# A change to a kernel

A Trainium2 kernel in Tile. Each change is traced through the code before it is run; then its result is given, and at the end why.

## The inputs

From the reference program:

~~~python
D_MODEL = 1024
BATCH = 1
SEQ = 1024
DEPTH = 2
N_MIXERS = 2
N_LRU = (DEPTH + 1) // 2
N_FOX = DEPTH // 2
D_RNN = D_MODEL
LRU_BLOCKS = 16
LRU_BLOCK_DIM = D_RNN // LRU_BLOCKS
CONV_WIDTH = 4
LRU_C = 8.0
N_HEADS = 16
HEAD_DIM = D_MODEL // N_HEADS
Q_BLOCK = 128
D_FF = 4 * D_MODEL
EPS = 1e-6
NEG_INF = -1e30
kernel_name = "hawk_fox_interleaved_trunk"
_drawn_inputs = setup_inputs
def setup_inputs(seed: int = 0) -> dict:
    key = jax.random.key(seed)
    ks = jax.random.split(key, 20)
    f32 = jnp.float32
    nrm = lambda k, shape, fan_in: jax.random.normal(k, shape, f32) * (fan_in ** -0.5)
    a0 = jax.random.uniform(ks[12], (N_LRU, D_RNN), f32, minval=0.9, maxval=0.999)
    return {
        "x": jax.random.normal(ks[0], (BATCH, SEQ, D_MODEL), f32),
        "mix_norm": 1.0 + 0.02 * jax.random.normal(ks[1], (DEPTH, D_MODEL), f32),
        "mlp_norm": 1.0 + 0.02 * jax.random.normal(ks[2], (DEPTH, D_MODEL), f32),
        "mlp_w1": nrm(ks[3], (DEPTH, D_MODEL, D_FF), D_MODEL),
        "mlp_w2": nrm(ks[4], (DEPTH, D_FF, D_MODEL), D_FF),
        "lru_w_in": nrm(ks[5], (N_LRU, D_MODEL, 2 * D_RNN), D_MODEL),
        "lru_conv_w": nrm(ks[6], (N_LRU, CONV_WIDTH, D_RNN), CONV_WIDTH),
        "lru_conv_b": 0.02 * jax.random.normal(ks[7], (N_LRU, D_RNN), f32),
        "lru_w_r": nrm(ks[8], (N_LRU, LRU_BLOCKS, LRU_BLOCK_DIM, LRU_BLOCK_DIM), LRU_BLOCK_DIM),
        "lru_b_r": 0.1 * jax.random.normal(ks[9], (N_LRU, LRU_BLOCKS, LRU_BLOCK_DIM), f32),
        "lru_w_i": nrm(ks[10], (N_LRU, LRU_BLOCKS, LRU_BLOCK_DIM, LRU_BLOCK_DIM), LRU_BLOCK_DIM),
        "lru_b_i": 0.1 * jax.random.normal(ks[11], (N_LRU, LRU_BLOCKS, LRU_BLOCK_DIM), f32),
        "lru_lambda": jnp.log(a0) - jnp.log1p(-a0),
        "lru_w_out": nrm(ks[13], (N_LRU, D_RNN, D_MODEL), D_RNN),
        "fox_w_in": nrm(ks[14], (N_FOX, D_MODEL, 3 * D_MODEL + N_HEADS), D_MODEL),
        "fox_b_f": jax.random.uniform(ks[15], (N_FOX, N_HEADS), f32, minval=1.0, maxval=6.0),
        "fox_q_gain": 1.0 + 0.02 * jax.random.normal(ks[16], (N_FOX, HEAD_DIM), f32),
        "fox_k_gain": 1.0 + 0.02 * jax.random.normal(ks[17], (N_FOX, HEAD_DIM), f32),
        "fox_w_out": nrm(ks[18], (N_FOX, D_MODEL, D_MODEL), D_MODEL),
    }
def setup_inputs(seed=0):
    import zlib
    import numpy as np
    out = dict(_drawn_inputs(seed))
    spreads = {}
    factors = {'mix_norm': 4.195,
     'lru_b_r': 5.683,
     'lru_b_i': 3.745,
     'fox_q_gain': 8.0,
     'fox_k_gain': 8.0,
     'mlp_norm': 3.873}
    for name, (base, spread) in spreads.items():
        noise = np.random.default_rng([zlib.crc32(name.encode()), seed]).standard_normal(out[name].shape)
        drawn = base * np.exp(spread * noise) if base else spread * noise
        out[name] = __import__('jax').numpy.asarray(drawn.astype(out[name].dtype))
    for name, factor in factors.items():
        out[name] = (out[name] * factor).astype(out[name].dtype)
    return out
~~~

## The kernel

This version passes the check below. Parts that the changes do not touch are left out, as marked.

~~~python
# ... lines 1 to 4 stand in the diff
from concourse.masks import make_identity
from concourse._compat import with_exitstack
F32 = mybir.dt.float32
F32R = mybir.dt.float32r
AF = mybir.ActivationFunctionType
ALU = mybir.AluOpType
PSUM = bass.MemoryType.PSUM
DRAM = bass.MemoryType.DRAM
P = 128
# ... lines 14 to 17 left out
def tile_trunk(
    ctx: ExitStack,
# ... lines 20 to 34 left out
    fox_w_in: bass.AP,
# ... lines 36 to 40 left out
):
    nc = tc.nc
    S = x.shape[1]
    D = x.shape[2]
    FF = mlp_w1.shape[2]
    NH = fox_b_f.shape[1]
    HD = D // NH
    HPT = P // HD
    KT = D // P
    TT = S // P
    H = S // 2
    HB = H // P
    NCH = FF // D
    HALVES = (slice(0, H), slice(H, S))
    const = ctx.enter_context(tc.tile_pool(name="const", bufs=1))
    dram = ctx.enter_context(tc.tile_pool(name="dram", bufs=1, space=DRAM))
    def scope(name, side=None):
        return tc.tile_pool(name=name, bufs=1, side=side, reuse_waits="tile")
    now = {}
    psum = ctx.enter_context(tc.tile_pool(name="psum", bufs=1, space=PSUM))
    BANKS = {"pj": (0, 1), "sc": (2, 3), "tp": (4, 5), "mn": (6,), "pv": (7,),
             "out": (0, 1, 2, 3, 6, 7, 4, 5)}
    taken = {}
    def bank(tag):
        if isinstance(tag, str):
# ... lines 66 to 75 stand in the diff
    ones_h = const.tile([P, P], F32R, name="ones_h")
    pcol = const.tile([P, 2 * P], F32, name="pcol")
    sp8 = const.tile([P, 2, KT], F32, name="sp8")
    eps = const.tile([P, 1], F32, name="eps")
    nc.gpsimd.memset(eps, EPS)
    rho = const.tile([P, S], F32, name="rho")
    unit = const.tile([P, 1], F32, name="unit")
    nc.gpsimd.memset(unit, 1.0)
# ... lines 84 to 109 stand in the diff
    def pair_tiles(pool, tag):
        return [
            (
                pool.tile([P, S], F32R, tag=f"{tag}h{k}", name=f"{tag}h{k}"),
                pool.tile([P, S], F32R, tag=f"{tag}l{k}", name=f"{tag}l{k}"),
            )
            for k in range(KT)
        ]
    def gain_split(dst, src, g, sl):
        xh, xl = dst
        nc.scalar.activation(xh[:, sl], src, AF.Identity, scale=g)
        nc.vector.scalar_tensor_tensor(
            xl[:, sl], src, g, xh[:, sl].bitcast(F32), ALU.mult, ALU.subtract
        )
    def sumsq_add(ssq, src, first, hf, tmp):
        acc = ssq[:, HALVES[hf]]
        if first:
            nc.scalar.activation(acc, src, AF.Square)
        else:
            sq = tmp("sq")
            nc.scalar.activation(sq, src, AF.Square)
            nc.gpsimd.tensor_tensor(acc, acc, sq, ALU.add)
    def rsqrt(dst, v, bias, tmp, table):
        t = tmp("rs")
        with tc.issue_after(table):
            nc.scalar.activation(t, v, AF.Ln, bias=bias)
            nc.scalar.activation(dst, t, AF.Exp, scale=-0.5)
        t = tmp("rs")
        nc.scalar.activation(t, dst, AF.Square)
        nc.vector.scalar_tensor_tensor(t, v, bias, t, ALU.add, ALU.mult)
        nc.vector.tensor_scalar(t, t, -0.5, 1.5, ALU.mult, ALU.add)
        nc.vector.tensor_tensor(dst, dst, t, ALU.mult)
    def ln_exp_table():
        return tc.keep_in_program_order(
            nc.scalar.preload_act_table_set("natural_log_exp_and_others")
        )
    def mean_bcast(sq, ones, tmp, tag="mn"):
# ... lines 147 to 159 stand in the diff
            tag = share.get(name, name)
            return pool.tile([P, H], dt, tag=tag, name=f"t_{name}", bufs=bufs.get(tag, 1))
        return tmp
# ... lines 163 to 170 stand in the diff
        tmp = temps(st, sq=2)
        xt = []
        def load_x(hf):
            for t in range(hf * HB, (hf + 1) * HB):
                xt.append(st.tile([P, D], F32, name=f"xt{t}"))
                nc.sync.dma_start(xt[t], x[0, t * P:(t + 1) * P, :])
        prows = []
        for i in range(2):
            prows.append(st.tile([P, P], F32, name=f"prow{i}"))
            nc.vector.memset(prows[i], 0.0)
        n_rows = [0, 0]
        def rows(i, name, *aps):
            cols[name] = i * P + n_rows[i]
            c0 = 0
            for ap in aps:
                n, w = ap.shape
                nc.scalar.dma_start(prows[i][n_rows[i]:n_rows[i] + n, c0:c0 + w], ap)
                c0 += w
            n_rows[i] += n
        def to_columns(i):
            ps = bank("mn")
# ... lines 192 to 199 left out
        first_w = [load_w(lru_w_in[0], 0, c0) for c0 in (D, 0)]
        load_x(1)
        rows(1, "mlp", mlp_norm.rearrange("l (k p) -> (l k) p", p=P))
# ... lines 203 to 210 left out
        nc.vector.memset(cst[:, 0, :], 1.0 / D)
        nc.vector.memset(cst[:, 1, :], 0.0)
        for j in range(HPT):
            hs_ = slice(j * HD, (j + 1) * HD)
            nc.vector.memset(cst[hs_, 1, hs_], 1.0 / HD)
        nc.vector.tensor_copy(ones_d, cst[:, 0, :])
        nc.vector.tensor_copy(ones_h, cst[:, 1, :])
        def lru_rates():
            lam = pcol[:, cols["lam"]:cols["lam"] + KT]
            s1 = st.tile([P, KT], F32, name="s1")
            s2 = st.tile([P, KT], F32, name="s2")
            s3 = st.tile([P, KT], F32, name="s3")
            s4 = st.tile([P, KT], F32, name="s4")
            nc.vector.scalar_tensor_tensor(s1, lam, -1.0, lam, ALU.mult, ALU.min)
            nc.scalar.activation(s1, s1, AF.Sigmoid)
            nc.vector.tensor_scalar(s2, s1, -1.0, 2.0, ALU.mult, ALU.add)
            nc.vector.reciprocal(s2, s2)
            nc.vector.tensor_tensor(s2, s2, s1, ALU.mult)
            nc.vector.tensor_tensor(s3, s2, s2, ALU.mult)
            n_terms = 10
            nc.vector.memset(s4, 2.0 / (2 * n_terms - 1))
            for j in range(n_terms - 2, -1, -1):
                nc.vector.tensor_tensor(s4, s4, s3, ALU.mult)
                nc.vector.tensor_scalar(s4, s4, 1.0, 2.0 / (2 * j + 1), ALU.mult, ALU.add)
            nc.vector.tensor_tensor(s4, s4, s2, ALU.mult)
            nc.vector.tensor_scalar(s1, lam, -1.0, 0.0, ALU.mult, ALU.max)
            nc.vector.tensor_tensor(s4, s4, s1, ALU.add)
            nc.vector.tensor_scalar(sp8[:, 0, :], s4, 8.0, None, ALU.mult)
            nc.vector.tensor_scalar(sp8[:, 1, :], s4, -8.0, None, ALU.mult)
        ssq = st.tile([P, S], F32, name="ssq")
        for hf in range(2):
            sl = HALVES[hf]
            xk = []
            for k in range(KT):
                ps = bank(("tp", "sc", "pv", "tp", "sc")[k % 5])
# ... lines 246 to 250 left out
                gain_split(acts[k], ps, col("mix", k), sl)
                xk.append(st.tile([P, H], F32, tag="xk", name="xk", bufs=2 * KT))
                nc.vector.tensor_copy(xk[k], ps)
                sumsq_add(ssq, xk[k], k == 0, hf, tmp)
                nc.sync.dma_start(x_sp[k][:, sl], xk[k])
            norm_rho(ssq, hf, tmp)
            if hf == 0:
                to_columns(1)
                lru_rates()
        for v, r0 in ((1.0, 0), (-1.0, 4)):
            rows_v = st.tile([NH, 2, S], F32, tag="pm", name="pm", bufs=2)
            nc.gpsimd.memset(rows_v, v)
# ... lines 263 to 283 stand in the diff
            nc.vector.tensor_tensor(t, a, b, ALU.subtract)
            return t
        yield "p1", x11
        yield "p2", x21
        t1 = made(x12, x11)
        yield "p5", t1
        t2 = made(x22, t1)
        yield "p6", t2
        yield "p7", made(x22, x12)
        yield "p3", x22
        yield "p4", made(x21, t2)
    def strassen(nd, load, right, evict, sp, n_s, behind=None):
# ... lines 296 to 310 stand in the diff
                return s2
            if p in ("p5", "p7"):
                return kept[u][0 if p == "p5" else 2]
            if p == "p3":
                a12 = raw(12, u)
                nc.vector.tensor_tensor(a12, a12, kept[u][1], ALU.subtract)
                return a12
            return raw({"p1": 11, "p2": 12, "p4": 22}[p], u)
        def new_banks(n):
            n_sets = 8 // nd
            s = (sets[0] + min(n, n_sets - 1)) % n_sets
            return [bank(s * nd + q) for q in range(nd)]
        banks = {}
        for p in PRODUCTS:
            if p in ("p1", "p2", "p5"):
                banks[p] = new_banks(("p1", "p2", "p5").index(p))
            else:
                banks[p] = banks["p5" if p == "p3" else "p1"]
            fresh = p in ("p1", "p2", "p5")
            for u in range(nu):
                src = left(p, u)
                w = weight_unit(src)
                for ii in range(ni):
                    i = u * ni + ii
                    x = right(p, i)
                    for q in range(nd):
                        c = (ii * nd + q) * P
                        wh, wl = w[:, 0, c:c + P], w[:, 1, c:c + P]
                        ps = banks[p][q]
                        go = dict(skip_group_check=not fresh)
                        nc.tensor.matmul(ps, wh, x[:, 0], start=fresh and i == 0, stop=False, **go)
                        nc.tensor.matmul(ps, wl, x[:, 0], start=False, stop=False, **go)
                        nc.tensor.matmul(ps, wh, x[:, 1], start=False, stop=i == NP - 1, **go)
# ... lines 344 to 347 left out
        sets[0] += min(3, 8 // nd - 1)
    def mixer_out(name, w2d, ys, g0, close):
        tu = ops_st.enter_context(scope(f"tu_{name}"))
        units = {
            p: [
                tu.tile([P, 2, H], F32R, name=f"u{p}{i}") if i < NP - 1 or p == "p1" else None
                for i in range(NP)
# ... lines 355 to 357 left out
        ssq = rho
        order = [i + a * NP for i in range(NP) for a in range(2)]
        ND = 3
        with scope(f"tp_{name}") as tp:
            tmp = temps(tp)
            xs, begun, last = {}, {}, None
            def prepare(i):
                for (a, hf), xd in xs.items():
                    nc.scalar.activation(
                        xd, xd, AF.Identity, scale=col("mlp", g0 + i + a * NP)
                    )
                new = lambda: tp.tile([P, H], F32, tag="t", name="t", bufs=3)
# ... lines 370 to 396 stand in the diff
                if n >= ND:
                    begin(d)
                a, i = divmod(d, NP)
                for hf in range(2):
# ... lines 401 to 407 stand in the diff
                    xs[a, hf] = xd
                if n % 2:
                    if i == NP - 1:
                        close()
                        last = ops_st.enter_context(scope(f"tv_{name}", "right"))
# ... lines 413 to 419 stand in the diff
            def norm():
                for hf in range(2):
                    norm_rho(rho, hf, lambda n, dt=F32: hp.tile(
                        [P, H], dt, tag="t", name=f"t_{n}", bufs=6), hf)
            for g in range(FF // (4 * P)):
                held, h = {}, {}
                def load(blk, u):
                    nh, kh = blk // 10 - 1, blk % 10 - 1
                    r, c = (kh * NP + 2 * u) * P, (4 * g + 2 * nh) * P
                    return w1[r:r + 2 * P, c:c + 2 * P].rearrange("(i p) n -> p i n", p=P)
                def store(p, q, t):
                    nc.sync.dma_start(hid[2 * g + q][PRODUCTS.index(p)], t)
                def hidden(key, q, c, hf):
                    t = hp.tile([P, H], F32, tag="h", name="h", bufs=8)
                    nc.vector.scalar_tensor_tensor(
                        t, c, 0.0, rho[:, HALVES[hf]], ALU.max, ALU.mult
# ... lines 436 to 438 left out
                def evict(p, q, ps):
                    if p in ("p1", "p6", "p5"):
                        held[p, q] = t = hp.tile([P, H], F32, tag="cp", name="cp", bufs=6)
                        nc.scalar.copy(t, ps)
# ... lines 443 to 445 left out
                    else:
                        t = held[{"p2": "p1", "p7": "p5", "p3": "p6"}[p], q]
                        nc.vector.tensor_tensor(t, ps, t, ALU.add)
                        hidden({"p2": 11, "p7": 22, "p3": 12}[p], q, t, p != "p2")
                    if p == "p4":
                        new = lambda: hp.tile([P, H], F32, tag="t", name="t", bufs=6)
                        for o, src in operand_sums(new, *(h[k, q] for k in (11, 12, 21, 22))):
                            store(o, q, src)
                strassen(2, load, lambda p, i: units[p][i], evict, sp, 2, None if g else norm)
        ops_st.close()
        between()
        with scope(f"t{layer}") as tp, scope(f"x{layer}") as xp, scope(f"q{layer}") as sp2:
            xs = [xp.tile([P, S], F32, name=f"x{d}") for d in range(KT)]
            sets[0] = 0
# ... lines 460 to 466 stand in the diff
                    j = NP * ch + u
                    r = (4 * (j // 2) + 2 * kh + j % 2) * P
                    return w2[r:r + P, nh * H:(nh + 1) * H].rearrange("(i p) n -> p i n", p=P)
# ... lines 470 to 476 stand in the diff
                    for n, hf, done in {
                        "p1": ((0, 0, False),), "p2": ((0, 0, True),), "p6": ((0, 1, False),),
                        "p5": ((1, 1, False),), "p7": ((1, 1, True),), "p3": ((0, 1, True),),
                        "p4": ((1, 0, True),),
                    }[p]:
                        d = q + n * NP
                        xd = xs[d][:, HALVES[hf]]
# ... lines 484 to 491 stand in the diff
        with scope("lru") as lp:
            def tmp(name, dt=F32):
                return lp.tile([P, S], dt, tag=name, name=f"l_{name}", bufs=1 + (name == "g"))
            graws = []
            for i in range(2):
                graws.append(lp.tile([P, 2, P], F32, name=f"graw{i}"))
                nc.gpsimd.memset(graws[i], 0.0)
            def gates(c, xc, xch, xcl, g, gh, gl):
                rg, ig = (tmp(bias) for bias in ("br", "bi"))
                for gi, (gt, bias) in enumerate(((rg, "br"), (ig, "bi"))):
                    for sl in HALVES:
                        ps = bank("tp")
# ... lines 504 to 510 left out
                a2 = tmp("a2")
                nc.scalar.activation(a2, rg, AF.Square)
                nc.vector.scalar_tensor_tensor(th, a2, 1.0, th, ALU.add, ALU.mult)
                nc.scalar.activation(th, th, AF.Sqrt)
                nc.gpsimd.tensor_tensor(ig, ig, xc, ALU.mult)
                nc.vector.tensor_tensor(ig, ig, th, ALU.mult)
                hs = tmp("hs")
                nc.vector.tensor_tensor_scan(hs, rg, ig, 0.0, ALU.mult, ALU.add)
                nc.vector.tensor_tensor(g, g, hs, ALU.mult)
                split_to(ys[c][0], ys[c][1], g)
            conv = None
            for c in range(KT):
                wx = load_w(lru_w_in[0], 0, D + c * P) if c else first_w[0]
                graw = graws[c % 2]
                for gi, gw in enumerate((lru_w_r, lru_w_i)):
                    for j in range(HPT):
                        js = slice(j * HD, (j + 1) * HD)
                        nc.sync.dma_start(graw[js, gi, js], gw[0, c * HPT + j])
                wg = load_w(lru_w_in[0], 0, c * P) if c else first_w[1]
                xp = lp.tile([P, 3 + S], F32, tag="xp", name="xp", bufs=1)
                nc.gpsimd.memset(xp[:, 0:3], 0.0)
                for hf in range(2):
                    ps = bank("pj")
                    project(ps, wx, acts, hf)
                    nc.vector.tensor_tensor(
                        xp[:, 3 + hf * H:3 + (hf + 1) * H], ps, rho[:, HALVES[hf]], ALU.mult
# ... lines 537 to 543 left out
                nc.vector.tensor_scalar(
                    xc, xp[:, 0:S], col("cw", c), col("cb", c), ALU.mult, ALU.add
                )
                for j in range(1, 4):
                    nc.vector.scalar_tensor_tensor(
                        xc, xp[:, j:j + S], col("cw", j * KT + c), xc, ALU.mult, ALU.add
# ... lines 550 to 552 left out
                g = tmp("g")
                for hf in range(2):
                    ps = bank("sc")
                    project(ps, wg, acts, hf)
                    nc.vector.tensor_tensor(g[:, HALVES[hf]], ps, rho[:, HALVES[hf]], ALU.mult)
                nc.scalar.activation(g, g, AF.Gelu_apprx_tanh)
# ... lines 559 to 566 stand in the diff
    def operands():
        now["a"] = a_st.enter_context(scope("a1", "right"))
        acts2.extend(pair_tiles(now["a"], "a"))
    def fin0(p, d, hf, xd, tmp):
        sl = HALVES[hf]
        gain_split(acts2[d], xd, col("mix", KT + d), sl)
# ... lines 573 to 583 stand in the diff
        mask = fp.tile([P, H], F32, name="mask")
        nc.gpsimd.memset(mask, 0.0)
        nc.gpsimd.affine_select(
            out=mask[:, H - P:], in_=mask[:, H - P:], compare_op=ALU.is_ge, fill=NEG,
            base=0, pattern=[[-1, P]], channel_multiplier=1,
        )
        gqk = fp.tile([P, 1], F32, name="gqk")
        nc.vector.tensor_copy(gqk, col("qkg"))
        nc.vector.tensor_scalar(gqk[:HD], gqk[:HD], HD ** -0.5, None, ALU.mult)
        table = ln_exp_table().ins
        def head_norm(ps, gain, hf):
            n = tmp("hn")
# ... lines 596 to 624 stand in the diff
                )
                nc.scalar.copy(k1[HD:, sl], n[HD:])
                nc.vector.tensor_tensor(
                    k1[:HD, sl], n[HD:], k1[HD:, sl].bitcast(F32), ALU.subtract
# ... lines 629 to 635 stand in the diff
            def half(hf):
                sl = HALVES[hf]
                ps = bank("pj")
                project(ps, w, acts2, hf)
                vn = tmp("sq")
                nc.vector.tensor_tensor(vn, ps, rho[:, sl], ALU.mult)
                pt = bank("mn")
                for b in range(HB):
                    nc.tensor.transpose(
                        pt[:, b * P:(b + 1) * P], vn[:, b * P:(b + 1) * P], ident
                    )
                src = pt.rearrange("p (b j d) -> p b j d", b=HB, j=HPT)
                for j in range(HPT):
                    vs = V[j][:, hf * HB:(hf + 1) * HB]
                    split_to(vs[:, :, 0, :], vs[:, :, 1, :], src[:, :, j, :])
            return V, half
        def softmax_rows(head, i):
            q1, q2, k1, k2 = head
            w = (i + 1) * P
            qs = slice(i * P, (i + 1) * P)
            E = fp.tile([P, S], F32, tag="E", name="E", bufs=4)
            mx = None
            cuts = [0, w] if w <= H else [0, min(H, w - 2 * P), w]
            for c0, c1 in zip(cuts, cuts[1:]):
                n = c1 - c0
                nn = max(n, 2 * P)
                ps = bank("sc")
                ks = slice(c0, c0 + nn)
                nc.tensor.matmul(ps[:, :nn], q1[:, qs], k1[:, ks], start=True, stop=False)
                nc.tensor.matmul(ps[:, :nn], q2[:, qs], k2[:, ks], start=False, stop=True)
                mc = fp.tile([P, 1], F32, tag="mx", name="mx", bufs=8)
                nc.vector.tensor_tensor_reduce(
                    E[:, c0:c1], ps[:, :n],
                    mask[:, H - n:] if c1 == w else zero.to_broadcast([P, n]),
                    -1.0, BIG if mx is None else mx, ALU.add, ALU.min, mc,
                )
                mx = mc
            den = fp.tile([P, 1], F32, tag="den", name="den", bufs=8)
            with tc.issue_after(table):
                nc.scalar.activation(
                    E[:, :w], E[:, :w], AF.Exp, bias=mx, scale=-1.0, accum_out=den
                )
            rden = fp.tile([P, 1], F32, tag="rden", name="rden", bufs=8)
            nc.vector.reciprocal(rden, den)
            nc.gpsimd.tensor_scalar(E[:, :w], E[:, :w], rden, 1.0, ALU.mult, ALU.mult)
            return E
        def transpose_rows(Es, b2, skip):
            pth = fp.tile([P, 2, 2, P], F32R, tag="pth", name="pth", bufs=PT_BUFS)
            ptl = fp.tile([P, 2, 2, P], F32R, tag="ptl", name="ptl", bufs=PT_BUFS)
            pt = bank("tp")
            for n, (bo, u) in enumerate(((1, 0), (1, 1), (0, 0), (0, 1))):
# ... lines 687 to 691 left out
            c0 = P if skip else 0
# ... lines 693 to 697 left out
            split_to(fh[:, c0:], fl[:, c0:], pt[:, c0:])
            return pth, ptl
        def weigh_values(po, V, pt, b2, first, last):
            for n, bo in enumerate((1, 0)):
                vb = V[:, 2 * b2 + bo].rearrange("p a d -> p (a d)")
                for m, src in enumerate(pt):
                    nc.tensor.matmul(
                        po[:, :2 * P], vb, src[:, n].rearrange("p u q -> p (u q)"),
                        start=first and n == 0 and m == 0, stop=last and n == 1 and m == 1,
                    )
        def put_out(h, g, po):
            lo = fp.tile([HD, 2 * P], F32, tag="lo", name="lo", bufs=2)
            nc.scalar.copy(lo, po[HD:, :2 * P])
            o = fp.tile([HD, 2 * P], F32, tag="o", name="o", bufs=2)
            nc.vector.tensor_tensor(o, po[:HD, :2 * P], lo, ALU.add)
            nc.sync.dma_start(
                o_sp[h // HPT, (h % HPT) * HD:(h % HPT + 1) * HD, g * 2 * P:(g + 1) * 2 * P], o
            )
        os_ = pair_tiles(now["a"], "a")
        def load_out(p):
            for sl in HALVES:
                o = tmp("hn")
                nc.sync.dma_start(o, o_sp[p][:, sl])
                split_to(os_[p][0][:, sl], os_[p][1][:, sl], o)
        heads, vals = {}, {}
        halves = {}
        def decay_rows(h):
# ... lines 725 to 757 stand in the diff
            lf = row("lf")[:NH]
            nc.vector.scalar_tensor_tensor(lf, z, -1.0, z, ALU.mult, ALU.min)
            sig = nc.scalar.activation(lf, lf, AF.Sigmoid)
            with tc.issue_after(sig.ins):
                nc.scalar.activation(lf, lf, AF.Ln, scale=-1.0, bias=1.0)
            t = ln_exp_table().ins
            nc.vector.scalar_tensor_tensor(z, z, 0.0, lf, ALU.min, ALU.add)
            nc.vector.tensor_tensor_scan(
                lf, unit[:NH].to_broadcast([NH, S]), z, 0.0, ALU.mult, ALU.add
            )
            chi, clo = row("chi", F32R)[:NH], row("clo", F32R)[:NH]
            split_to(chi, clo, lf)
            nc.sync.dma_start(c_sp[:, 2], chi.bitcast(F32))
            nc.sync.dma_start(c_sp[:, 3], clo.bitcast(F32))
            return t
        def prepare(h, step):
# ... lines 774 to 785 stand in the diff
                        vals[p], halves["v"] = values(p)
                    halves["v"](hf)
        groups = [(h, g) for h in range(NH) for g in range(TT // 2)]
        rows_of = {}
        def scores(i):
            if i < len(groups):
                h, g = groups[i]
                rows_of[i] = [softmax_rows(heads[h], 2 * g + u) for u in range(2)]
        waiting = None
        def finish(w):
            if w is not None:
                h, g, b2, po, pt = w
# ... lines 798 to 817 stand in the diff
                    load_out(p)
            scores(i + 1)
            Es = rows_of.pop(i)
            po = bank("pv")
            for b2 in range(g + 1):
                pt = transpose_rows(Es, b2, b2 == g)
                finish(waiting)
# ... lines 825 to 831 stand in the diff
        late.append((d, hf, xd))
        if p not in ("p3", "p4"):
            return
        while late:
            d, hf, xd = late.pop(0)
            ps = bank(d % 4)
            for b in range(HB):
                nc.tensor.transpose(ps[:, b * P:(b + 1) * P], xd[:, b * P:(b + 1) * P], ident)
            y = tmp("sq")
            nc.scalar.copy(y, ps)
            nc.sync.dma_start(
# ... lines 843 to 849 stand in the diff
    "fox_b_f", "fox_q_gain", "fox_k_gain", "fox_w_out",
]
def kernel(**inputs):
    import numpy as _np
    import concourse.bacc as _bacc
    import concourse.tile as _tile
    from concourse import mybir as _mybir
    from concourse.bass_utils import run_bass_kernel_spmd as _run
    nc = _bacc.Bacc("TRN2", target_bir_lowering=False, num_devices=1)
    arrays, args = {}, []
    for name in _INS:
        a = _np.ascontiguousarray(inputs[name])
        arrays[f"in_{name}_dram"] = a
        args.append(
            nc.dram_tensor(
                f"in_{name}_dram", a.shape, _mybir.dt.from_np(a.dtype), kind="ExternalInput"
            ).ap()
        )
    shape = tuple(inputs["x"].shape)
    args.append(nc.dram_tensor("out_0_dram", shape, F32, kind="ExternalOutput").ap())
# ... lines 870 to 873 left out
~~~

## The check

Each version is built for the chip and then run in the instruction-level simulator with its race detector on. The run must end, and the outputs must be finite and agree with the reference within bounds. A version can fail by a data race, a semaphore race, a deadlock, NaN or inf, wrong values, a read of memory that it has not written, or a refusal by the build. The simulator fills memory that was never written with NaN and refuses most reads of bytes that still belong to an earlier tile. Tile gives a tile its slot at its first write; tiles of one tag take their slots in the order in which the code first writes them, while other ready work may be reordered; a deadlock over slots is found when the kernel is built.

## Change 1, to the kernel above

~~~diff
--- before.py
+++ after.py
@@ -1,4 +1,4 @@
-from contextlib import ExitStack, contextmanager
+from contextlib import ExitStack
 import concourse.bass as bass
 import concourse.tile as tile
 from concourse import mybir
@@ -66,10 +66,6 @@
             n = taken[tag] = taken.get(tag, -1) + 1
             tag = BANKS[tag][n % len(BANKS[tag])]
         return psum.tile([P, H], F32, tag=f"b{tag}", name=f"ps_b{tag}", bufs=1)
-    @contextmanager
-    def weights(name):
-        with scope(f"w_{name}") as now["w"]:
-            yield
     ident = const.tile([P, P], F32, name="ident")
     make_identity(nc, ident)
     ones_d = const.tile([P, P], F32R, name="ones_d")
@@ -84,26 +80,46 @@
     x_sp = dram.tile([KT, P, S], F32, name="x_sp")
     o_sp = dram.tile([KT, P, S], F32, name="o_sp")
     c_sp = dram.tile([NH, 6, S], F32, name="c_sp")
-    def split_w(raw):
-        wh = now["w"].tile([P, KT, P], F32R, tag="wh", name="wh", bufs=2)
-        wl = now["w"].tile([P, KT, P], F32R, tag="wl", name="wl", bufs=2)
-        nc.scalar.copy(wh, raw)
-        nc.gpsimd.tensor_tensor(wl, raw, wh.bitcast(F32), ALU.subtract)
-        return wh, wl
-    def load_w(w2d, r0, c0):
-        raw = now["w"].tile([P, KT, P], F32, tag="raw", name="raw", bufs=2)
-        nc.sync.dma_start(
-            raw, w2d[r0:r0 + D, c0:c0 + P].rearrange("(k p) n -> p k n", p=P)
-        )
-        return split_w(raw)
-    def project(ps, w, acts, hf):
-        wh, wl = w
-        sl = HALVES[hf]
-        n = len(acts)
-        for k, (xh, xl) in enumerate(acts):
-            nc.tensor.matmul(ps, wh[:, k, :], xh[:, sl], start=k == 0, stop=False)
-            nc.tensor.matmul(ps, wl[:, k, :], xh[:, sl], start=False, stop=False)
-            nc.tensor.matmul(ps, wh[:, k, :], xl[:, sl], start=False, stop=k == n - 1)
+    turn = [0]
+    def raw_unit(src, pool=None, bufs=4):
+        t = (pool or wpool).tile([P, H], F32, tag="raw", name="wraw", bufs=bufs)
+        nc.sync.dma_start(t.rearrange("p (i n) -> p i n", n=src.shape[2]), src)
+        return t
+    def split_unit(src, hl, sub=None):
+        nc.scalar.copy(hl[:, 0], src)
+        (sub or nc.vector).tensor_tensor(hl[:, 1], src, hl[:, 0].bitcast(F32), ALU.subtract)
+        return hl
+    def weight_unit(src, shared=True):
+        turn[0] += 1
+        eng = nc.vector if shared and turn[0] % 7 in (1, 3, 5) else nc.gpsimd
+        hl = wpool.tile([P, 2, H], F32R, tag="whl", name="whl", bufs=4)
+        return split_unit(src, hl, eng)
+    def load_w(w2d, r0, *c0s, shared=False):
+        n = P // len(c0s)
+        ws = []
+        for u in range(2):
+            r = r0 + u * KT // 2 * P
+            if len(c0s) == 1:
+                t = raw_unit(
+                    w2d[r:r + H, c0s[0]:c0s[0] + P].rearrange("(k p) n -> p k n", p=P)
+                )
+            else:
+                t = wpool.tile([P, H], F32, tag="raw", name="wraw", bufs=4)
+                for j, c0 in enumerate(c0s):
+                    nc.sync.dma_start(
+                        t.rearrange("p (k j n) -> p k j n", j=len(c0s), n=n)[:, :, j],
+                        w2d[r:r + H, c0:c0 + n].rearrange("(k p) n -> p k n", p=P),
+                    )
+            ws.append(weight_unit(t, shared))
+        return ws
+    def project(ps, ws, acts, hf, ks=range(KT)):
+        for k in ks:
+            w, c = ws[k // (KT // 2)], k % (KT // 2) * P
+            wh, wl = w[:, 0, c:c + P], w[:, 1, c:c + P]
+            xh, xl = (a[:, HALVES[hf]] for a in acts[k])
+            nc.tensor.matmul(ps, wh, xh, start=k == 0, stop=False)
+            nc.tensor.matmul(ps, wl, xh, start=False, stop=False)
+            nc.tensor.matmul(ps, wh, xl, start=False, stop=k == KT - 1)
     def split_to(hi, lo, src):
         nc.scalar.copy(hi, src)
         nc.vector.tensor_tensor(lo, src, hi.bitcast(F32), ALU.subtract)
@@ -147,13 +163,15 @@
         sh = tmp("sh", F32R)
         sl = tmp("sl", F32R)
         split_to(sh, sl, sq)
-        ps = bank(tag)
-        nc.tensor.matmul(ps, ones, sh, start=True, stop=False)
-        nc.tensor.matmul(ps, ones, sl, start=False, stop=True)
-        return ps
+        def sums():
+            ps = bank(tag)
+            tc.keep_in_program_order(nc.tensor.matmul(ps, ones, sh, start=True, stop=False))
+            nc.tensor.matmul(ps, ones, sl, start=False, stop=True)
+            return ps
+        return sums
     def norm_rho(ssq, hf, tmp, tag="mn"):
         sl = HALVES[hf]
-        ps = mean_bcast(ssq[:, sl], ones_d, tmp, tag)
+        ps = mean_bcast(ssq[:, sl], ones_d, tmp, tag)()
         rsqrt(rho[:, sl], ps, eps, tmp, ln_exp_table().ins)
     def temps(pool, share={}, **bufs):
         def tmp(name, dt=F32):
@@ -163,8 +181,8 @@
     cols = {}
     nc.scalar.preload_act_table_set("natural_log_exp_and_others")
     ops_st = ctx.enter_context(ExitStack())
+    wpool = ctx.enter_context(scope("w"))
     first_st = ctx.enter_context(ExitStack())
-    first_st.enter_context(weights("first"))
     apool = first_st.enter_context(scope("a0"))
     acts = pair_tiles(apool, "a")
     with scope("start") as st:
@@ -263,21 +281,7 @@
             nc.scalar.dma_start(c_sp[:, r0:r0 + 2], rows_v)
     PRODUCTS = ("p1", "p2", "p6", "p5", "p7", "p3", "p4")
     NP = KT // 2
-    turn, sets = [0], [0]
-    def split_unit(pool, tag, bufs, src, sub=None, hl=None):
-        if hl is None:
-            hl = pool.tile([P, 2, H], F32R, tag=tag, name=tag, bufs=bufs)
-        nc.scalar.copy(hl[:, 0], src)
-        (sub or nc.vector).tensor_tensor(hl[:, 1], src, hl[:, 0].bitcast(F32), ALU.subtract)
-        return hl
-    def raw_unit(src):
-        t = now["w"].tile([P, H], F32, tag="raw", name="wraw", bufs=6)
-        nc.sync.dma_start(t.rearrange("p (i n) -> p i n", n=src.shape[2]), src)
-        return t
-    def weight_unit(src):
-        turn[0] += 1
-        eng = nc.gpsimd if turn[0] % 7 in (0, 2, 4, 6) else nc.vector
-        return split_unit(now["w"], "whl", 5, src, eng)
+    sets = [0]
     def operand_sums(tile, x11, x12, x21, x22):
         def made(a, b):
             t = tile()
@@ -296,15 +300,15 @@
         ni = 4 // nd
         nu = NP // ni
         kept = {}
-        def raw(blk, u):
-            return raw_unit(load(blk, u))
+        def raw(blk, u, *where):
+            return raw_unit(load(blk, u), *where)
         def total(tag, a, b, op):
             t = sp.tile([P, H], F32, tag=tag, name=tag, bufs=n_s)
             nc.vector.tensor_tensor(t, a, b, op)
             return t
         def left(p, u):
             if p == "p6":
-                a21, a22, a11 = raw(21, u), raw(22, u), raw(11, u)
+                a21, a22, a11 = (raw(blk, u, sp, 4) for blk in (21, 22, 11))
                 s1 = total("s1", a21, a22, ALU.add)
                 s2 = total("s2", s1, a11, ALU.subtract)
                 kept[u] = s1, s2, total("s3", a11, a21, ALU.subtract)
@@ -370,27 +374,13 @@
                 for p, src in operand_sums(new, xs[0, 0], xs[0, 1], xs[1, 0], xs[1, 1]):
                     if units[p][i] is None:
                         units[p][i] = last.tile([P, 2, H], F32R, name=f"u{p}{i}")
-                    split_unit(None, None, None, src, hl=units[p][i])
+                    split_unit(src, units[p][i])
             def begin(d):
-                ws = []
-                for u in range(2):
-                    r = u * NP * P
-                    ws.append(weight_unit(raw_unit(
-                        w2d[r:r + NP * P, d * P:(d + 1) * P].rearrange("(k p) n -> p k n", p=P)
-                    )))
+                ws = load_w(w2d, 0, d * P, shared=True)
                 ps = [bank("out") for hf in range(2)]
                 begun[d] = ws, ps
                 for hf in range(2):
-                    out_part(d, hf, range(KT - 1))
-            def out_part(d, hf, ks):
-                ws, ps = begun[d]
-                for k in ks:
-                    w, c = ws[k // NP], k % NP * P
-                    wh, wl = w[:, 0, c:c + P], w[:, 1, c:c + P]
-                    yh, yl = (y[:, HALVES[hf]] for y in ys[k])
-                    nc.tensor.matmul(ps[hf], wh, yh, start=k == 0, stop=False)
-                    nc.tensor.matmul(ps[hf], wl, yh, start=False, stop=False)
-                    nc.tensor.matmul(ps[hf], wh, yl, start=False, stop=k == KT - 1)
+                    project(ps[hf], ws, ys, hf, range(KT - 1))
             for d in order[:ND]:
                 begin(d)
             for n, d in enumerate(order):
@@ -401,7 +391,7 @@
                     sl = HALVES[hf]
                     xd = tp.tile([P, H], F32, tag="x", name="x", bufs=4)
                     nc.sync.dma_start(xd, x_sp[d][:, sl])
-                    out_part(d, hf, [KT - 1])
+                    project(begun[d][1][hf], begun[d][0], ys, hf, [KT - 1])
                     nc.vector.tensor_tensor(xd, begun[d][1][hf], xd, ALU.add)
                     nc.sync.dma_start(x_sp[d][:, sl], xd)
                     sumsq_add(ssq, xd, d == 0, hf, tmp)
@@ -413,7 +403,7 @@
                     prepare(i)
         return units
     hid = [dram.tile([7, P, H], F32, name=f"hid{j}") for j in range(FF // (2 * P))]
-    def mlp(layer, units, final, between, after):
+    def mlp(layer, units, final, between):
         w1, w2 = mlp_w1[layer], mlp_w2[layer]
         with scope(f"s{layer}") as sp, scope(f"h{layer}") as hp:
             sets[0] = 1
@@ -460,7 +450,7 @@
             def load_x(n, hf):
                 for d in range(n * NP, (n + 1) * NP):
                     nc.sync.dma_start(xs[d][:, HALVES[hf]], x_sp[d][:, HALVES[hf]])
-            tmp = temps(xp, {"sh": "sq", "sl": "sq", "rs": "sq"}, sq=3)
+            tmp = temps(xp, sq=3)
             for ch in range(NCH):
                 def load(blk, u):
                     nh, kh = blk // 10 - 1, blk % 10 - 1
@@ -470,7 +460,7 @@
                 def right(p, i):
                     t = tp.tile([P, H], F32, tag="traw", name="traw", bufs=6)
                     nc.sync.dma_start(t, hid[NP * ch + i][PRODUCTS.index(p)])
-                    return split_unit(tp, "thl", 6, t)
+                    return split_unit(t, tp.tile([P, 2, H], F32R, tag="thl", name="thl", bufs=6))
                 def evict(p, q, ps):
                     if ch == q == 0 and p in ("p1", "p2", "p6", "p7"):
                         load_x(*{"p1": (0, 0), "p2": (0, 1), "p6": (1, 1), "p7": (1, 0)}[p])
@@ -484,8 +474,6 @@
                         nc.vector.tensor_tensor(xd, ps, xd, ALU.add)
                         if done and ch == NCH - 1:
                             final(p, d, hf, xd, tmp)
-                    if p == "p3" and q == 3 and ch == NCH - 1:
-                        after(tmp)
                 strassen(4, load, right, evict, sp2, 4)
     with ExitStack() as ys_st:
         ys = pair_tiles(ys_st.enter_context(scope("ys", "right")), "b")
@@ -559,8 +547,6 @@
                 conv = c, xc, xch, xcl, g, gh, gl
             gates(*conv)
         first_st.close()
-        mw_st = ctx.enter_context(ExitStack())
-        mw_st.enter_context(weights("m0"))
         units = mixer_out("b0", lru_w_out[0], ys, 0, ys_st.close)
     a_st = ctx.enter_context(ExitStack())
     acts2, begun = [], set()
@@ -573,11 +559,10 @@
         sumsq_add(rho, xd, hf not in begun, hf, tmp)
         begun.add(hf)
         nc.sync.dma_start(x_sp[d][:, sl], xd)
-    mlp(0, units, fin0, operands, lambda tmp: norm_rho(rho, 1, tmp, 2))
-    mw_st.close()
+    mlp(0, units, fin0, operands)
     PT_BUFS = 3
-    PREP_AT = (0, 1, 3)
-    with weights("fox"), scope("fox") as fp:
+    PREP_AT = (0, 1, 2, 3)
+    with scope("fox") as fp:
         tmp = temps(fp, {"rs": "sh", "hf": "sl"}, hn=2, sq=2, sh=2)
         zero = fp.tile([P, 1], F32, name="zero")
         nc.gpsimd.memset(zero, 0.0)
@@ -596,29 +581,27 @@
             nc.vector.tensor_tensor(n, ps, rho[:, HALVES[hf]], ALU.mult)
             sq = tmp("sq")
             nc.scalar.activation(sq, n, AF.Square)
-            f = tmp("hf")
-            pm = mean_bcast(sq, ones_h, tmp)
-            rsqrt(f, pm, eps, tmp, table)
-            nc.vector.scalar_tensor_tensor(n, n, gain, f, ALU.mult, ALU.mult)
-            return n
+            sums = mean_bcast(sq, ones_h, tmp)
+            def rest():
+                f = tmp("hf")
+                rsqrt(f, sums(), eps, tmp, table)
+                nc.vector.scalar_tensor_tensor(n, n, gain, f, ALU.mult, ALU.mult)
+                return n
+            return rest
         def query_key(h):
-            raw = now["w"].tile([P, KT, P], F32, tag="raw", name="raw", bufs=2)
-            for j in range(2):
-                c0 = j * D + h * HD
-                nc.sync.dma_start(
-                    raw[:, :, j * HD:(j + 1) * HD],
-                    fox_w_in[0][:, c0:c0 + HD].rearrange("(k p) n -> p k n", p=P),
-                )
-            w = split_w(raw)
+            w = load_w(fox_w_in[0], 0, h * HD, D + h * HD)
             q1, q2, k1, k2 = (
                 fp.tile([np_, S], F32R, tag=n, name=n, bufs=3)
                 for n, np_ in (("q1", P), ("q2", HD + 4), ("k1", P), ("k2", HD + 4))
             )
-            def half(hf):
-                sl = HALVES[hf]
+            rest = {}
+            def begin(hf):
                 ps = bank("pj")
                 project(ps, w, acts2, hf)
-                n = head_norm(ps, gqk, hf)
+                rest[hf] = head_norm(ps, gqk, hf)
+            def end(hf):
+                sl = HALVES[hf]
+                n = rest[hf]()
                 nc.scalar.copy(q1[:HD, sl], n[:HD])
                 nc.vector.tensor_tensor(
                     q2[:HD, sl], n[:HD], q1[:HD, sl].bitcast(F32), ALU.subtract
@@ -629,7 +612,7 @@
                 )
                 nc.sync.dma_start(q1[HD:, sl].bitcast(F32), q1[:HD, sl].bitcast(F32))
                 nc.sync.dma_start(k2[:HD, sl].bitcast(F32), k1[HD:, sl].bitcast(F32))
-            return (q1, q2, k1, k2), half
+            return (q1, q2, k1, k2), begin, end
         def values(p):
             w = load_w(fox_w_in[0], 0, 2 * D + p * P)
             V = [fp.tile([P, TT, 2, HD], F32R, tag="v", name="v", bufs=4) for j in range(HPT)]
@@ -725,33 +708,33 @@
             _, q2, _, k2 = heads[h]
             nc.sync.dma_start(q2[HD:, :].bitcast(F32), c_sp[h, 2:6])
             nc.sync.dma_start(k2[HD:, :].bitcast(F32), c_sp[h, 0:4])
+        def row(name, dt=F32):
+            return fp.tile([P, S], dt, tag="E", name=name, bufs=4)
         def decay():
-            raw = now["w"].tile([P, KT, P], F32, tag="raw", name="raw", bufs=2)
+            Q = 32
+            M = Q + NH
+            raw = row("raw")[:, :KT * M].rearrange("p (k m) -> p k m", m=M)
             nc.vector.memset(raw, 0.0)
             nc.sync.dma_start(
                 raw[:, :, :NH], fox_w_in[0][:, 3 * D:].rearrange("(k p) n -> p k n", p=P)
             )
-            Q = 32
-            w = now["w"].tile([P, KT, P], F32R, tag="wh", name="wf", bufs=2)
+            w = row("wf", F32R)[:, :KT * M].rearrange("p (k m) -> p k m", m=M)
             nc.scalar.copy(w, raw)
             nc.gpsimd.tensor_tensor(
-                w[:, :, Q:Q + NH], raw[:, :, :NH], w[:, :, :NH].bitcast(F32), ALU.subtract
+                w[:, :, Q:M], raw[:, :, :NH], w[:, :, :NH].bitcast(F32), ALU.subtract
             )
-            def row(name, dt=F32):
-                return fp.tile([P, S], dt, tag="E", name=name, bufs=4)
             z = row("z")[:NH]
             for hf in (1, 0):
-                if hf == 0:
-                    norm_rho(rho, 0, tmp)
+                norm_rho(rho, hf, tmp)
                 sl = HALVES[hf]
                 ps = bank("pj")
                 for k, a2 in enumerate(acts2):
                     for m in range(2):
                         nc.tensor.matmul(
-                            ps, w[:, k, :], a2[m][:, sl],
+                            ps[:M], w[:, k, :], a2[m][:, sl],
                             start=k == 0 and m == 0, stop=k == KT - 1 and m == 1,
                         )
-                nc.scalar.copy(z[:, sl], ps[Q:Q + NH])
+                nc.scalar.copy(z[:, sl], ps[Q:M])
                 nc.vector.tensor_tensor(z[:, sl], ps[:NH], z[:, sl], ALU.add)
             nc.vector.tensor_tensor(z, z, rho[:NH], ALU.mult)
             nc.vector.tensor_scalar(z, z, 1.0, col("bf")[:NH], ALU.mult, ALU.add)
@@ -774,12 +757,14 @@
             if h >= NH:
                 return
             if step == 0:
-                heads[h], halves["qk"] = query_key(h)
+                heads[h], halves["begin"], halves["end"] = query_key(h)
                 if h > 1:
                     decay_rows(h)
             if step < 2:
-                halves["qk"](step)
-            else:
+                halves["begin"](step)
+            if step in (1, 2):
+                halves["end"](step - 1)
+            if step > 2:
                 p, hf = divmod(h + 1, HPT)
                 if p < NH // HPT:
                     if hf == 0:
@@ -798,20 +783,23 @@
                 weigh_values(po, vals[h // HPT][h % HPT], pt, b2, b2 == 0, b2 == g)
                 if b2 == g:
                     put_out(h, g, po)
-        heads[0], first_qk = query_key(0)
+        heads[0], first_qk, end_qk = query_key(0)
         first_qk(1)
         table = decay()
         first_qk(0)
+        end_qk(1)
         vals[0], first_v = values(0)
-        for hf in range(2):
-            first_v(hf)
-        for hf in range(2):
-            prepare(1, hf)
-            decay_rows(hf)
+        first_v(0)
+        end_qk(0)
+        first_v(1)
+        for step in range(3):
+            prepare(1, step)
+        for h in range(2):
+            decay_rows(h)
         scores(0)
         for i, (h, g) in enumerate(groups):
-            for step in range(3):
-                if g == PREP_AT[step] and (h > 0 or step == 2):
+            for step in range(4):
+                if g == PREP_AT[step] and (h > 0 or step == 3):
                     prepare(h + 1, step)
             if h == NH - 1 and g == 1:
                 for p in range(KT - 1):
@@ -825,7 +813,6 @@
                 waiting = (h, g, b2, po, pt)
         finish(waiting)
         load_out(KT - 1)
-    mw_st.enter_context(weights("m1"))
     units = mixer_out("b1", fox_w_out[0], os_, KT, a_st.close)
     late = []
     def fin1(p, d, hf, xd, tmp):
@@ -843,7 +830,7 @@
                 out[0, HALVES[hf], d * P:(d + 1) * P].rearrange("(b p) n -> p b n", p=P),
                 y.rearrange("p (b n) -> p b n", b=HB),
             )
-    mlp(1, units, fin1, lambda: None, lambda tmp: None)
+    mlp(1, units, fin1, lambda: None)
 _INS = [
     "x", "mix_norm", "mlp_norm", "mlp_w1", "mlp_w2", "lru_w_in", "lru_conv_w", "lru_conv_b",
     "lru_w_r", "lru_b_r", "lru_w_i", "lru_b_i", "lru_lambda", "lru_w_out", "fox_w_in",
~~~

### Trace

1. The hunks, in the diff's order.
 - The imports drop `contextmanager`, and `weights` goes.
 - `split_w`, `load_w` and `project` are rewritten on one pool `wpool`: tag `raw` has 4 slots of 2 KiB and tag `whl` has 4 slots of 4 KiB.
 - `mean_bcast` returns a closure `sums`. The bank and both matmuls move into it, and the first matmul is wrapped in `keep_in_program_order`. `norm_rho` calls the closure at once.
 - `wpool` opens before `first_st`. `split_unit` gets new arguments. The raw tiles of `p6` come from `sp`.
 - `begin`/`out_part` of `mixer_out` use `load_w`/`project`.
 - `mlp` loses `after`, and `tmp` over `xp` loses its sharing map.
 - `PREP_AT` gets four entries.
 - `head_norm` returns `rest`. `query_key` returns `begin` and `end`.
 - `decay` puts its weights in tag `E`, uses M = 48 columns and calls `norm_rho` for both halves.
 - `prepare` and the fox prologue are reordered.

2. Weight indices. With one column argument, `r = r0 + u * KT // 2 * P` gives 0 and 512. Each unit covers 512 rows, a [128, 4, 128] view of a 512-element tile. `project` at k = 0, 3, 4, 7 takes unit 0, 0, 1, 1 and column 0, 384, 0, 384. `start` is true at k = 0 and `stop` at k = 7, so `range(KT - 1)` followed by `[KT - 1]` forms one group. With two arguments, n = 64 and the view `(k j n)` puts q in columns 0..63 and k in 64..127 of each block, which is the old layout. This closes.

3. Weight slots. `first_w` takes four `raw` and four `whl` tiles. At c = 0, `wx` is consumed by two projections and `wg` by two more. At c = 1, `load_w` reuses slots whose readers are earlier in the code. `begin` in `mixer_out` keeps three d values open: order[:3] asks for six `whl` tiles out of four. The third waits for the first's final `[KT - 1]` matmuls, if all three are begun before any is finished.

4. Is step 3 a new cycle? The printed code says `for d in order[:ND]: begin(d)`, with ND = 3. The loop then says `if n >= ND: begin(d)`, so `begin` runs in the loop only for later entries. The third `begin` needs two `whl` slots while begun[0] and begun[4] hold all four. The final k = 7 matmul of begun[0] comes later in program order, but it depends only on ys and on its own weights. Its bank is already held, so the scheduler may place it ahead of the blocked third `begin`. Two `out` banks per d give six banks for three d values, so no bank is needed either. The old code had five `whl` slots for the same six tiles, so the same wait existed. No cycle follows from these lines.

5. Space. In `mlp` the weight tiles were 6·2 + 5·4 = 32 KiB and are now 8 + 16 in `wpool` plus 8 in `sp`, again 32. In fox they were 2·(4 + 4 + 4) = 24 KiB and are now 24. Growth is nil there. `xp` asks for only `sq` in `fin0` and `fin1`, so the missing map costs nothing.

6. `decay` operands. Tag `E` tiles have 1024 elements and KT·M = 384 fits. The memset covers all 48 columns, the DMA fills 0..15, the copy writes all of `w`, and the subtraction fills 32..47. `ps[:M]` starts at partition 0 and `ps[Q:M]` at 32, both written by the matmuls. Six `E` tiles use four slots: `chi` follows the last read of `raw`, and `clo` follows the last read of `w`. This closes.

7. Deferred tiles in the fox prologue. `temps(fp, {"rs": "sh", "hf": "sl"}, hn=2, sq=2, sh=2)` with `bufs.get(tag, 1)` gives tag `sl` exactly one slot, shared by `sl` and `hf`. `first_qk(1)` runs `head_norm`, which calls `mean_bcast` and writes sh#1 and sl#1. Their last readers are the matmuls inside `sums`, which run only from `end_qk(1)`. Can the next `sl` tile get the slot?

8. Next comes `table = decay()`. Its loop starts at hf = 1 with `norm_rho(rho, hf, tmp)`, which writes sh#2 (second slot) and then sl#2. sl#2 needs sl#1 released, and sl#1's last reader is `matmul(ps, ones, sl, ...)` in `end_qk(1)`. Reordering could pull that matmul forward only if its output bank were free. Its `ps` is `bank("mn")`, and `BANKS["mn"]` is `(6,)` with `bufs=1`. `norm_rho` takes a `b6` tile earlier in the code, so the tile of `end_qk(1)` is first written after it, once `norm_rho`'s tile is released.

9. The cycle:
 - sl#2 waits for the matmul of `end_qk(1)` to read sl#1.
 - That matmul waits for bank 6.
 - Bank 6 waits for `norm_rho`'s second matmul and for `rsqrt` to read its result.
 - The second matmul reads sl#2.

 Two slots in `sh` do not help. `keep_in_program_order` on the first matmul only adds to the cycle. In the version before, the matmuls of `mean_bcast` were issued inside the call, so sl#1's reader preceded sl#2.

10. The steady state has the same shape. In `prepare(h, 1)`, `begin(1)` takes an `sl` tile, then `end(0)` allocates `hf` in the same tag. `hf` needs the `sums` of `end(1)`, which needs bank 6. Bank 6 is held until `scalar_tensor_tensor(t, v, bias, t, ...)` runs, and that waits for `Exp` into `hf`. A second cycle closes here, independent of the first.

11. Values, if no slot blocked. `after` carried `norm_rho(rho, 1, tmp, 2)` and is gone. `first_qk(1)` still precedes `decay()`, and `head_norm` issues `tensor_tensor(n, ps, rho[:, HALVES[hf]], ALU.mult)` at once. At that point rho's second half holds the per-partition sums from `fin0`, which differ by partition and so do not cancel in the head norm. Queries and keys of head 0 for tokens 512..1023 would be wrong but finite. This is a second fault, and it needs a run to appear.

12. Weighing. The slot cycle of steps 8 and 9 depends only on tile order and slot counts, so it holds on every schedule and is met when the kernel is built. The stale rho would be met only in simulation. The forecast is a deadlock over tag `sl` and bank 6, with wrong values behind it.

Verdict before the run: it deadlocks (chance of passing: 3 in 100).

### Result

The version deadlocked.

~~~text
DeadlockException: Deadlock detected!
Tile t_sl_8302 (needed by I-8304, InstTensorTensor from kernel.py::125) is waiting for a slot of tag 'sl' of pool 'fox' (bufs=1); all of that tag's slots are held by t_sl_8291.
Tile whl_8865 (needed by I-8866, InstTensorCopy from kernel.py::89) is waiting for a slot of tag 'whl' (without tag= or offset=, a tile's tag is its name) of pool 'w' (bufs=4); all of that tag's slots are held by whl_8440, whl_8445, whl_8544, whl_8550.
Tile wraw_9416 (needed by I-9417, InstDMACopy from kernel.py::109) is waiting for a slot of tag 'raw' of pool 'w' (bufs=4); all of that tag's slots are held by wraw_8863, wraw_8868, wraw_8992, wraw_8998.
Tile ps_b1_8505 (needed by I-8506, InstMatmult from kernel.py::120) is waiting for a slot of tag 'b1' of pool 'psum' (bufs=1); all of that tag's slots are held by ps_b1_8386.
Tile ps_b0_8557 (needed by I-8558, InstMatmult from kernel.py::120) is waiting for a slot of tag 'b0' of pool 'psum' (bufs=1); all of that tag's slots are held by ps_b0_8450.
If the tiles on a line above must be live at the same time, raise bufs= for their tag or give some of them another tag.
  line 857, in kernel: with _tile.TileContext(nc) as tc:
~~~

## Trying a fix

Steps 7 to 10 found this fault: `t_sl_8302` is decay's tile and `t_sl_8291` that of `first_qk(1)`, in the message's one-slot tag `sl`. This repair gives both pending halves an `sl` slot without growing the pool, and normalises `rho` before `first_qk(1)`, step 11's fault.

~~~diff
--- before.py
+++ after.py
@@ -564,5 +564,5 @@
     PREP_AT = (0, 1, 2, 3)
     with scope("fox") as fp:
-        tmp = temps(fp, {"rs": "sh", "hf": "sl"}, hn=2, sq=2, sh=2)
+        tmp = temps(fp, {"rs": "sh", "hf": "sl"}, hn=2, sh=2, sl=2)
         zero = fp.tile([P, 1], F32, name="zero")
         nc.gpsimd.memset(zero, 0.0)
@@ -784,7 +784,7 @@
                 if b2 == g:
                     put_out(h, g, po)
+        table = decay()
         heads[0], first_qk, end_qk = query_key(0)
         first_qk(1)
-        table = decay()
         first_qk(0)
         end_qk(1)
~~~

Two begun halves now hold two `sh` and two `sl` slots, and `rs` and `hf` wait only for reads earlier in the code. `decay()` normalises both halves of `rho` before the first projection. `sq` falls to one slot, whose tiles are all read at once, so the temporaries stay at 14 KiB; two `sl` slots without that cut might overflow a nearly full SBUF. The main remaining risk is a later fault that the build had not reached. Chance of passing: 83 in 100.

The patched version passed the check.

The run confirms that the two hunks together pass; neither was tested alone, and the patched version was not run on a chip. The patch cures the fault for the check. With `decay()` moved to the front, no half of head 0 is pending when `norm_rho` takes its `sl` tile, and with two `sl` slots both halves can be pending afterwards. Either of the two takes away the pair of tiles in the message's first line; the second slot is what `first_qk(0)` before `end_qk(1)` and `begin(1)` before `end(0)` still need. The patch gives up the change's order, in which head 0's first projection stands ahead of `decay()`, and one `sq` slot. The pass does not prove that the stale `rho` alone would have failed.

## Why change 1 failed

The deciding rule, that tiles of one tag are first written in code order, comes from the stated check; the counts of slots and banks come from the code. Before the change, `mean_bcast` issued the reader of its `sl` within the call, so one slot was enough. For `rho` the rule is plain program order: a read placed before the normalisation gets the raw sums. The removed `after` had kept that order for the second half.

On a chip. The build stops while the instructions are being ordered, so no program exists and nothing reaches a chip.

The trace in hindsight. Steps 7 to 9 decided it, and step 10 holds in the code. Recounted and upheld: 384 columns in `decay`, 32 KiB of weight tiles before and after in `mlp`, 24 KiB in fox, and one slot for `sl` in the failing version.

Step 9's remark that `keep_in_program_order` "only adds to the cycle" was a guess about the builder and was not needed. The message names the `sl` slot and both of its tiles but has no line for bank 6; that link rests on `BANKS["mn"]`, its one slot and the code-order rule.

Step 10's second cycle was not run separately, since the build stopped with the first in place. The patched version removes it through the second `sl` slot, so `end(0)` can write `hf` while the tile of `begin(1)` is still unread. Step 11's stale `rho` was not run alone either; the patched version lacks it, because `decay()` comes first.

Steps 3 and 4 are wrong about what the third `begin` in `mixer_out` waits for. `project(ps[hf], ws, ys, hf, range(KT - 1))` reads the first unit of each pair for k = 0 to 3, and the later `[KT - 1]` call reads only the second unit. So the first units of begun[0] and begun[4] are free after their own `begin`, and those two slots serve the third. It need not wait for a final k = 7 matmul, and begun[0] and begun[4] do not hold all four slots. For the same reason the wait that step 4 ascribes to the old five slots did not exist. Step 4's conclusion, that no cycle follows, stands, and the patched version builds with four slots.

To carry over. When a consumer is moved into a closure that runs later, list every tile taken between the two calls under the producer's tag, shared names included, and every tile under the consumer's output tag. With one slot in each, a helper between them that takes both tags, and fills its output tile from its tile of the first tag, closes a cycle.
